# A change to a kernel

A Trainium2 kernel in raw Bass. Each change is traced through the code before it is run; then its result is given, and at the end why.

## The inputs

From the reference program:

~~~python
D_MODEL = 2048
BATCH = 1
SEQ = 256
DEPTH = 1
HEAD_DIM = 128
N_HEADS_TOTAL = D_MODEL // HEAD_DIM
N_HEADS_A = N_HEADS_TOTAL // 2
N_HEADS_B = N_HEADS_TOTAL - N_HEADS_A
DIFF_QK_DIM = HEAD_DIM // 2
WIDTH_A = N_HEADS_A * HEAD_DIM
WIDTH_B = N_HEADS_B * HEAD_DIM
MIX_WIDTH = WIDTH_A + WIDTH_B
IN_PROJ_WIDTH = 3 * WIDTH_A + 3 * WIDTH_B
DILATED_PATTERNS = ((128, 1), (512, 4), (2048, 16))
D_FF = -(-8 * D_MODEL // (3 * 256)) * 256
ROPE_THETA = 10000.0
RMS_EPS = 1e-6
Q_BLOCK = 128
CHUNK = 64
ROPE_THETA_2 = 500000.0
N_MEM = 256
EPS = 1e-6
MLA_HEADS = 8
MLA_NOPE = 128
MLA_ROPE = 64
MLA_V = 128
MLA_Q_LORA = 512
MLA_KV_LORA = 256
DSA_HEADS = 8
DSA_HEAD_DIM = 128
DSA_ROT = DSA_HEAD_DIM // 4
IDX_HEADS = 16
IDX_DIM = 64
IDX_ROT = IDX_DIM // 4
TOPK_MAX = 256
X_HEADS = 4
X_HEAD_DIM = 128
D_FF_2 = 4 * D_MODEL
MIX_WIDTH_2 = MLA_HEADS * MLA_V + DSA_HEADS * DSA_HEAD_DIM
D_IN = int(sum(IN_SPLITS))
_drawn_inputs = setup_inputs
def setup_inputs(seed=0):
    out = dict(first_inputs(seed))
    for name, value in second_inputs(seed + 1).items():
        if name != "x":
            out[name + "_2"] = value
    return out
def setup_inputs(seed=0):
    import zlib
    import numpy as np
    out = dict(_drawn_inputs(seed))
    spreads = {}
    factors = {'g_out_a': 2.715,
     'lambda_q1': 2.81,
     'lambda_k1': 8.0,
     'lambda_q2': 8.0,
     'g_subln_b': 3.432,
     'g_mix_2': 2.994,
     'g_cq_2': 8.0,
     'g_ckv_2': 8.0,
     'g_cross_2': 8.0,
     'g_mem_2': 8.0,
     'g_mlp_2': 9.739,
     'g_final_2': 7.868}
    for name, (base, spread) in spreads.items():
        noise = np.random.default_rng([zlib.crc32(name.encode()), seed]).standard_normal(out[name].shape)
        drawn = base * np.exp(spread * noise) if base else spread * noise
        out[name] = __import__('jax').numpy.asarray(drawn.astype(out[name].dtype))
    for name, factor in factors.items():
        out[name] = (out[name] * factor).astype(out[name].dtype)
    return out
~~~

## The kernel

This version passes the check below. Parts that the changes do not touch are left out, as marked.

~~~python
import numpy as np
import concourse.bass as bass
from concourse import mybir
F32 = mybir.dt.float32
F32R = mybir.dt.float32r
I32 = mybir.dt.int32
ALU = mybir.AluOpType
ACT = mybir.ActivationFunctionType
AX = mybir.AxisListType.X
P = 128
S = 256
MT = S // P
D = 2048
KD = D // P
DFF1, DFF2 = 5632, 8192
IN1, IN2 = 6144, 5008
BANK = 512
RAW, SPLIT = 8, 4
TILE = 1024
# ... lines 20 to 25 left out
KB = 1024
# ... lines 27 to 36 left out
O_CQ, O_CKV, O_KR, O_QD, O_KD, O_VD, O_QI, O_KI, O_WI = 0, 512, 768, 832, 1856, 2880, 3904, 4928, 4992
# ... lines 38 to 54 left out
    def __init__(self, sem, step=1):
        self.sem, self.step, self.n, self.values, self.counted = sem, step, 0, {}, False
    def next(self, *name):
        self.n += self.step
        self.values[name] = self.n
        return self.sem, self.step
    def at(self, *name):
        return self.sem, self.values[name] if self.counted else 1
# ... lines 63 to 69 left out
def build(nc, a, out):
# ... lines 71 to 77 left out
    def sb(name, region, off, shape, dt=F32):
        start, size = plan[region]
        n = 4 * int(np.prod(shape))
        assert off + n <= size, (name, off, n, size)
        return nc.alloc_sbuf_tensor_at(name, [P] + list(shape), dt, offset=start + off)
# ... lines 83 to 88 left out
    acc = [sb(f"ada_acc{i}", "acc", 8 * KB * i, [D]) for i in range(2)]
# ... lines 90 to 101 left out
    gsc = small("gain_cols", [KD])
    trig = small("trig", [2, MT, NROT])
    one = small("one", [1])
    mhalf = small("minus_half", [16])
    sil = small("silu_c", [KD])
# ... lines 107 to 120 left out
    x_T = sb("x_T", "h", 16 * KB, [KD, S])
    rope_a = [sb("rope_t", "rope", 0, [TILE])] + [sb(f"rope_u{i}", "rope", 4 * KB + 2 * KB * i, [512]) for i in range(2)]
    gate_row = sb("gate_row", "big", 50 * KB, [D])
    diag = {2: sb("diag2", "h", 8 * KB, [KD, P])}
    bias_row = sb("gate_bias", "rope", 0, [D])
    gain_row = sb("gate_gain_rows", "acc", 0, [D])
# ... lines 127 to 130 left out
    up_lo = [sb(f"up_low_part{i}", "acc", 8 * KB * i, [4, S]) for i in range(2)]
    up_sum = [sb(f"up_sum{i}", "acc", 8 * KB * i + 4 * KB, [4, S]) for i in range(2)]
# ... lines 133 to 137 left out
    gated = sb("gated_first_half", "acc", 0, [MT, TILE])
    x_junk = [sb(f"x_junk{m}", "big", (24 + 4 * m) * KB, [TILE]) for m in range(MT)]
    out_junk = [sb(f"out_junk{m}", "acc", (8 + 4 * m) * KB, [TILE]) for m in range(MT)]
# ... lines 141 to 148 left out
    sil_t = sb("silu_tmp", "h", 11 * KB, [KD])
# ... lines 150 to 154 left out
    mem_hi = sb("mem_hi", "big", 24 * KB, [KD, S], F32R)
    mem_lo = sb("mem_lo", "big", 40 * KB, [KD, S], F32R)
# ... lines 157 to 159 left out
    pj = sb("proj_2", "big", 0, [MT, IN2])
    qiT = sb("q_idx_T", "big", 40 * KB, [8, P])
    rel = [sb("idx_relu0", "big", 44 * KB, [4, S]), sb("idx_relu1", "acc", 0, [4, S])]
    cq_hi = sb("cq_hi", "big", 48 * KB, [6, S], F32R)
    cq_lo = sb("cq_lo", "big", 54 * KB, [6, S], F32R)
    cq_junk = sb("cq_junk", "rope", 0, [512])
# ... lines 166 to 173 stand in the diff
    mla_k0 = sb("mla_k0", "rope", 0, [MT, 512])
    mla_v0 = sb("mla_v0", "rope", 4 * KB, [MT, 512])
    KM = [mla_k0[:, :, :], pj[:, :, O_QD + 512:O_QD + 1024]]
    VM = [mla_v0[:, :, :], pj[:, :, O_KD + 512:O_KD + 1024]]
    QM = [pj[:, :, O_VD:O_VD + 512], pj[:, :, O_VD + 512:O_VD + 1024]]
    qr = sb("mla_q_rope", "big", 60 * KB, [MT, 8, 64])
    qrT = sb("q_rope_T", "acc", 8 * KB, [2, S])
    kept_o = sb("dsa_0_o_T", "big", 60 * KB, [4, S])
    work2 = [sb(f"w2_{n}", region, o * KB, [TILE]) for n, region, o in (("qT", "big", 40), ("kT", "big", 44), ("s0", "acc", 0), ("s1", "big", 48))]
# ... lines 183 to 188 left out
    g_row = sb("g_final_rows", "acc", 0, [D])
    ps = nc.alloc_psum_tensor("ps", [P, 8, BANK], F32)
# ... lines 191 to 193 left out
    def col_tiles(w, nk, c0, width=BANK):
        n0 = len(weights)
        for j in range(nk // 2):
            rows = w[2 * j * P:(2 * j + 2) * P, c0:c0 + width]
            weights.append((rows.rearrange("(k p) n -> p k n", p=P), width))
        return n0
    def row_tiles(w, *orders):
        n0 = len(weights)
        for half, order in enumerate(orders):
            for kt in order:
                weights.append((w[kt * P:(kt + 1) * P, half * TILE:(half + 1) * TILE], 0))
        return n0
    N_KC = col_tiles(a["w_k_cross_2"][0], KD, 0)
    N_VC = col_tiles(a["w_v_cross_2"][0], KD, 0)
# ... lines 208 to 212 left out
    for col in WIN_C[3:]:
        col_tiles(a["w_in"][0], KD, col)
    MIX_ORDER = [*range(8, 16), *range(8)]
    N_WO = row_tiles(a["w_out"][0], MIX_ORDER, MIX_ORDER)
    N_GATE, N_UP1 = [], []
    for i in range(DFF1 // BANK):
        N_GATE.append(col_tiles(a["w_gate"][0], KD, i * BANK))
        N_UP1.append(col_tiles(a["w_up"][0], KD, i * BANK))
    N_D1 = row_tiles(a["w_down"][0], range(DFF1 // P), range(DFF1 // P))
    W2_C = [O_QI, O_CKV, O_QI + 512, O_CQ, O_QD, O_KD, O_VD, O_QD + 512, O_KD + 512, O_VD + 512]
    CKR, KIW = O_QD - O_CKV, IN2 - O_KI
    w_also = {}
    SLOTS2 = []
    def slot_2(kind, i, w, nk, c0, width=BANK):
        SLOTS2.append((kind, i, len(weights), nk, width))
        col_tiles(w, nk, c0, width)
    def in2_slot(s):
        slot_2("in2", s, a["w_in_2"][0], KD, W2_C[s], CKR if s == 1 else BANK)
        if s == 1:
            for n in range(len(weights) - 8, len(weights)):
                j = n - len(weights) + 8
                w_also[n] = (a["w_in_2"][0][2 * j * P:(2 * j + 2) * P, O_KI:IN2].rearrange("(k p) n -> p k n", p=P), CKR)
# ... lines 235 to 238 left out
        slot_2("kvb", i, a["w_kvb_2"][0], 2, BANK * i)
    for i in range(4):
        slot_2("qb", i, a["w_qb_2"][0], 4, 384 * i, 384)
    for s in range(5, 10):
        in2_slot(s)
    N_W2 = SLOTS2[0][2]
    N_WO2 = row_tiles(a["w_out_2"][0], range(KD), range(KD))
    BEAT2 = N_W2 + 24
    slot2_at = {n0 - BEAT2: x for x, (_, _, n0, _, _) in enumerate(SLOTS2)}
    slot2_of = {n - BEAT2: x for x, (_, _, n0, nk, _) in enumerate(SLOTS2) for n in range(n0, n0 + nk // 2)}
    IN2_X = {i: x for x, (kind, i, _, _, _) in enumerate(SLOTS2) if kind == "in2"}
    QB_X = {i: x for x, (kind, i, _, _, _) in enumerate(SLOTS2) if kind == "qb"}
    QX_ORDER = [(0, 0), (0, 1), (1, 0), (0, 2), (0, 3), (1, 1), (1, 2), (1, 3)]
# ... lines 252 to 254 left out
    N_OX = row_tiles(a["w_o_cross_2"][0], range(4), range(4))
    N_UP2 = [col_tiles(a["w_up_2"][0], KD, i * BANK) for i in range(DFF2 // BANK)]
    N_D2 = row_tiles(a["w_down_2"][0], range(DFF2 // P), range(DFF2 // P))
    N_END = len(weights)
    ADA = [(None, c, kt) for c in range(4) for kt in range(KD)]
    ADA += [(part, kt, half) for part in range(2, 6) for kt in range(KD) for half in range(2)]
    PART_AT = {part: 32 * part for part in range(2, 6)}
    ACC_OF = (0, None, 1, 1, 0, 1)
# ... lines 263 to 314 left out
    def signal(name, step=1):
        signals.append(Signal(nc.alloc_semaphore(name), step))
        return signals[-1]
    s_raw = [signal(f"s_raw{r}", 16) for r in range(RAW)]
    s_parc, s_park, s_parl, s_par, s_parg, s_mem, s_x, s_gfin, s_out = (signal(n, 16) for n in ("s_par_c", "s_par_k", "s_par_l", "s_par", "s_par_g", "s_mem", "s_x", "s_gfin", "s_out"))
    s_hi, s_lo, s_mm, s_ada = (signal(n) for n in ("s_hi", "s_lo", "s_mm", "s_ada"))
    s_srch, s_srcl = signal("s_src_hi"), signal("s_src_lo")
    s_v, s_a, s_g = signal("s_vector_own"), signal("s_scalar_own"), signal("s_pool_own")
    s_vec2, s_half, s_one, s_ones, s_ct, s_c, s_colt, s_cols, s_sile, s_sil1, s_lam, s_lame, s_ang, s_trig = (
        signal(n) for n in ("s_vec2_zeroed", "s_minus_half", "s_one", "s_ones", "s_c_transposed", "s_c", "s_cols_transposed", "s_cols", "s_silu_exp", "s_silu",
                            "s_lambda_sums", "s_lambda_exp", "s_angles", "s_trig"))
    s_adat, s_mod, s_gsc = signal("s_ada_sums"), signal("s_mod"), signal("s_gain")
    s_sqs, s_rsq, s_nx, s_nxa = (signal(n) for n in ("s_squares", "s_root", "s_rows_v", "s_rows_a"))
    s_memt, s_memh, s_meml = signal("s_mem_transposed"), signal("s_mem_hi"), signal("s_mem_lo")
    s_xt, s_xe = signal("s_x_transposed"), signal("s_x_copied")
    s_nt, s_hh, s_hf, s_hl = signal("s_norm_transposed"), signal("s_h_hi"), signal("s_h_full"), signal("s_h_lo")
    s_post, s_kxt, s_kxc = signal("s_slot_copied"), signal("s_cross_k_transposed"), signal("s_cross_k_copied")
    s_rope = signal("s_rope")
    s_qkt, s_qke, s_sc, s_ng, s_ex, s_pr, s_pt, s_pe, s_o, s_ov, s_oa = (
        signal(n) for n in ("s_qk_transposed", "s_qk_copied", "s_scores", "s_maxima", "s_exps", "s_weights", "s_p_transposed",
                            "s_p_copied", "s_pv", "s_out_vector", "s_out_scalar"))
    s_diag, s_gbt, s_gbe = signal("s_gate_diagonal"), signal("s_gate_spread"), signal("s_gate_copied")
    s_bias, s_gbv, s_grow = signal("s_bias_added"), signal("s_gate_done"), signal("s_gate_rows_loaded", 16)
    s_mixt, s_mixa, s_mixv = signal("s_mix_transposed"), signal("s_mix_copied_a"), signal("s_mix_copied_v")
    s_y, s_yf, s_xa, s_half0 = signal("s_rows_done"), signal("s_rows_read"), signal("s_x_added"), signal("s_first_half_read")
# ... lines 340 to 346 stand in the diff
    s_kept = signal("s_dsa_0_kept")
    s_oxh, s_oxl = signal("s_cross_o_hi"), signal("s_cross_o_lo")
    s_fin, s_fina = signal("s_final_rows"), signal("s_final_rows_a")
    def two(f):
        return [f(i, m) for i in range(4) for m in range(MT)]
    units = []
    for g in range(4):
        QT, KT = (w[:, :].rearrange("p (u n) -> p u n", u=4) for w in work1[:2])
        qk = lambda base, g=g: [(mu * S + m * P, proj[:, m, base + 512 * mu + P * g:base + 512 * mu + P * (g + 1)]) for mu in range(2) for m in range(MT)]
        units.append(dict(
            name=f"B{g}", p=1, par=g % 2, diff=True, normed=True, nkts=(1, 2), scale=64 ** -0.5, buf=work1, q=qk(3072), k=qk(4096),
            pairs=[[(QT[64 * e:64 * e + 64, mu, :], KT[64 * e:64 * e + 64, mu, :])] for e in range(2) for mu in range(2)],
# ... lines 359 to 361 left out
    for g in range(2):
        QT, KT = (w[:, :].rearrange("p (u n) -> p u n", u=4) for w in work1[:2])
        qk = lambda base, g=g: two(lambda i, m: (i * S + m * P, proj[:, m, base + (4 * g + i) * P:base + (4 * g + i + 1) * P]))
        units.append(dict(
            name=f"A{g}", p=1, par=g, diff=False, normed=True, nkts=(1, 2), scale=128 ** -0.5, buf=work1, q=qk(0), k=qk(1024),
            pairs=[[(QT[:, i, :], KT[:, i, :])] for i in range(4)],
# ... lines 368 to 370 left out
    QT2, KT2 = (w[:, :].rearrange("p (u n) -> p u n", u=4) for w in work2[:2])
    for g in range(2):
        qk = lambda base, g=g: two(lambda i, m: (i * S + m * P, pj[:, m, base + (4 * g + i) * P:base + (4 * g + i + 1) * P]))
        units.append(dict(
            name=f"D{g}", p=1, par=g, diff=False, normed=False, nkts=(1, 2), scale=128 ** -0.5, buf=work2, q=qk(O_QD), k=qk(O_KD),
            pairs=[[(QT2[:, i, :], KT2[:, i, :])] for i in range(4)],
            v=lambda i, kt, g=g: pj[:, kt, O_VD + (4 * g + i) * P:O_VD + (4 * g + i + 1) * P],
            mask=lambda t: selb[:, t, 0:(t + 1) * P]))
    for g in range(2):
        qrv = qr[:, :, :, :].rearrange("p m h n -> p m (h n)")
        units.append(dict(
            name=f"M{g}", p=1, par=g, diff=False, normed=False, nkts=(1, 2), scale=192 ** -0.5, buf=work2,
# ... lines 383 to 389 stand in the diff
    CROSS = [dict(name=f"X{g}", g=g, bank=4 + 2 * g, scale=128 ** -0.5, qT=b[0], pT=(b[1], b[0]), sc=b[2:]) for g, b in enumerate((work2, work3))]
    mix_col = lambda k: k * P if k < 8 else 3072 + 512 * (k % 2) + P * ((k - 8) // 2)
    MIX_KTS = {"B0": range(8, 12), "B1": range(12, 16), "A0": range(0, 4), "A1": range(4, 8)}
    def mix_parts(kt):
        return (h_hi[:, kt, :], h_lo[:, kt, :]) if kt < 8 else (mixb_hi[:, kt - 8, :], mixb_lo[:, kt - 8, :])
    def mix_bank_parts(key, b):
        k = MIX_KTS[key][2 * b]
        both = (h_hi[:, k:k + 2, :], h_lo[:, k:k + 2, :]) if k < 8 else (mixb_hi[:, k - 8:k - 6, :], mixb_lo[:, k - 8:k - 6, :])
        return [part.rearrange("p k n -> p (k n)") for part in both]
    def mix2_parts(kt, n=1):
        src, k = (mix0, kt) if kt < 4 else (mix1, kt - 4) if kt < 8 else ((h_hi, h_lo), kt)
        return [part[:, k:k + n, :].rearrange("p k n -> p (k n)") for part in src]
# ... lines 402 to 408 left out
    def up_half(i, a, c0):
        b = UP_BANKS[i % 2][2 * a]
        return ps[:, b:b + 2, c0:c0 + S]
# ... lines 412 to 416 left out
    def pair_of(u, t):
        b0 = 4 * u["p"] + 2 * t
        return ps[:, b0:b0 + 2, :]
    ROWS2 = [(0, "g_pre_attn"), (16, "g_pre_ffn"), (32, "g_mix_2"), (48, "g_cross_2"), (64, "g_mem_2"), (80, "g_mlp_2"),
             (96, "g_cq_2"), (100, "g_ckv_2"), (102, "g_post_ffn"), (118, "g_out_a"), (119, "g_subln_b")]
    def load_rows2(queue, signal, row, name):
        n = a[name].shape[1] // P
        queue.dma_start(vec2[row:row + n, :], a[name].rearrange("o (k n) -> (o k) n", n=P)).then_inc(*signal.next())
    def sync_program(Y):
# ... lines 426 to 429 left out
        for f, (kind, i) in enumerate(fetches):
# ... lines 431 to 441 left out
            if kind == "w":
                src, width = weights[i]
                dst = raw[r][:, 0:2 * width].rearrange("p (k n) -> p k n", k=src.shape[1]) if width else raw[r][:, :]
                if i in w_also:
                    also, c0 = w_also[i]
                    Y.dma_start(dst[:, :, c0:width], also).then_inc(*s_raw[r].next(f))
                    dst = dst[:, :, 0:c0]
            elif i < 64:
                _, c, kt = ADA[i]
                src = a["w_ada"][0][kt * P:(kt + 1) * P, 0:2 * D].rearrange("p (t n) -> p t n", t=2)[:, :, c * BANK:(c + 1) * BANK]
                dst = raw[r][:, :].rearrange("p (t n) -> p t n", t=2)
            else:
                part, kt, half = ADA[i]
                src = a["w_ada"][0][kt * P:(kt + 1) * P, part * D + half * TILE:part * D + (half + 1) * TILE]
                dst = raw[r][:, :]
            Y.dma_start(dst, src).then_inc(*s_raw[r].next(f))
# ... lines 458 to 461 left out
        for b in range(2):
            for c in range(2):
                Y.wait_ge(*(s_fin.at(1, 1, b) if c else s_fina.at(1, b)))
                c0 = c * TILE + b * BANK
                Y.dma_start(out[0, P:S, c0:c0 + BANK], x[:, 1, c0:c0 + BANK]).then_inc(*s_out.next(1, c, b))
# ... lines 467 to 471 left out
        for row, name in ROWS2[5:]:
# ... lines 473 to 493 left out
        def own(ins):
            ins.then_inc(*s_g.next())
            G.wait_ge(*s_g.now())
# ... lines 497 to 533 left out
    def tensor_program(T):
        def transposes(bank, items):
            for col, src in items:
                ins = T.transpose(ps[:, bank + col // BANK, col % BANK:col % BANK + P], src, ident[:, :])
            return ins
# ... lines 539 to 542 left out
        def col_tile(n, j, nk, b0, hi, lo, between=None):
# ... lines 544 to 555 left out
        def half_tile(name, n, half, hi, lo, ms, first, last, columns=(0, 1)):
# ... lines 557 to 562 left out
        def row_ends(name, n0, nk, parts, between=None, ready=None, in_pieces=False):
# ... lines 564 to 578 left out
        def ring_stage(name, n0, nk, hook, in_pieces=False):
# ... lines 580 to 599 left out
        def ada_sums(part, bank, quarters=(0, 1, 2, 3)):
            for q in quarters:
                if q == 0:
                    T.wait_ge(*s_ada.at(PART_AT[part] + 31))
                for k in range(4 * q, 4 * q + 4):
                    ins = T.matmul(ps[:, bank, k:k + 1], acc[ACC_OF[part]][:, k * P:(k + 1) * P], one[:, :], start=True, stop=True)
                if q == 3:
                    ins.then_inc(*s_adat.next(part))
        def ada_block_sums(c, q):
# ... lines 609 to 611 left out
            for b in (2 * q, 2 * q + 1):
                col = ps[:, 6 + c % 2, b:b + 1]
                c_b = slice((c % 2) * TILE + b * P, (c % 2) * TILE + (b + 1) * P)
                T.matmul(col, acc[0][:, c_b], one[:, :], start=True, stop=False)
                ins = T.matmul(col, acc[1][:, c_b], one[:, :], start=False, stop=True)
# ... lines 617 to 623 left out
        def unit_qr(u):
            T.wait_ge(*s_qke.at(u["name"], "q"))
            transposes(4 * u["p"], u["qr"]).then_inc(*s_qkt.next(u["name"], "r"))
        def unit_scores(u):
            T.wait_ge(*s_qke.at(u["name"], "done"))
            for t in range(MT):
                nk = u["nkts"][t] * P
                for i in range(4):
                    dst = pair_of(u, t)[:, i // 2, (i % 2) * nk:(i % 2 + 1) * nk]
                    ps_ = u["pairs"][i]
# ... lines 634 to 639 stand in the diff
            for t in range(MT):
                nk = u["nkts"][t] * P
                T.wait_ge(*s_pr.at(u["name"], t))
                for kt in range(u["nkts"][t]):
                    for i in range(n_out):
                        c0 = i * step * nk + kt * P
                        ins = T.transpose(pair_of(u, t)[:, kt, i * P:(i + 1) * P], sc[t][:, c0:c0 + P], ident[:, :])
                ins.then_inc(*s_pt.next(u["name"], t))
        def unit_pv(u):
            n_out = 2 if u["diff"] else 4
            for t in range(MT):
                T.wait_ge(*s_pe.at(u["name"], t))
                nkt = u["nkts"][t]
                pT = u["buf"][1 - t][:, :].rearrange("p (k n) -> p k n", k=2)
                for i in range(n_out):
                    for kt in range(nkt):
                        ins = T.matmul(pair_of(u, t)[:, 0, i * P:(i + 1) * P], pT[:, kt, i * P:(i + 1) * P], u["v"](i, kt),
                                       start=kt == 0, stop=kt == nkt - 1)
                ins.then_inc(*s_o.next(u["name"], t))
        def unit_pv_turned(u):
            b0 = 4 * u["p"]
            for t in range(MT):
                T.wait_ge(*s_pe.at(u["name"], t))
                pT = u["buf"][1 - t][:, :].rearrange("p (k n) -> p k n", k=2)
                for i in range(4):
                    c0 = (i % 2) * S + t * P
                    for kt in range(t + 1):
                        ins = T.matmul(ps[:, b0 + i // 2, c0:c0 + P], u["v"](i, kt), pT[:, kt, i * P:(i + 1) * P], start=kt == 0, stop=kt == t)
            ins.then_inc(*s_o.next(u["name"]))
        def unit_step(u, step):
            if step == 0:
                unit_qk(u)
# ... lines 672 to 678 stand in the diff
                (unit_pv if u["normed"] else unit_pv_turned)(u)
        def block_unit(name, t):
            if t == STARTS[name]:
                if name == "B0":
# ... lines 683 to 711 left out
        for n in range(40):
# ... lines 713 to 717 left out
            if n < 8:
                T.wait_ge(*s_meml.at(max(n, 1)))
                col_tile(n, n, KD, 0, mem_hi, mem_lo, between)
            elif n < 16:
                col_tile(n, n - 8, KD, 2, mem_hi, mem_lo, between)
            else:
# ... lines 724 to 728 left out
                col_tile(n, j, KD, 2 * s, h_hi, h_lo, between)
# ... lines 730 to 806 left out
        def ffn_transposes(m, pairs):
            for j in pairs:
                for k in range(2):
                    for r in (range(MT) if m == "both" else (m,)):
                        c0 = k * S + r * P if m == "both" else k * P
# ... lines 812 to 843 left out
        def gate_sums(r):
            for i in range(2):
                c = (2 * r + i) * BANK
                ins = T.matmul(ps[:, 6 + i, :], ones_sq[:, :], acc[ACC_OF[5]][:, c:c + BANK], start=True, stop=True)
            return ins
        def hidden(src, bank):
            return transposes(bank, [(c * S + m * P, src[:, m, c * P:(c + 1) * P]) for c in range(4) for m in range(MT)])
        for i in range(DFF1 // BANK):
            for j in range(8):
# ... lines 853 to 858 left out
                col_tile(N_GATE[i] + j, j, KD, 0, h_hi, h_lo)
# ... lines 860 to 864 left out
            for j in range(8):
                if j == 0 and i:
                    T.wait_ge(*s_um.at(i - 1))
                col_tile(N_UP1[i] + j, j, KD, 2, h_hi, h_lo)
# ... lines 869 to 897 left out
        x_transposes(H_W2, 2, 1)
        x_transposes(H_W2, 3, 0)
        x_transposes(H_W2, 3, 1)
        def latents(kind):
# ... lines 902 to 918 stand in the diff
                transposes(4, [(i * P, pj[:, m, O_QI + i * P:O_QI + (i + 1) * P]) for i in range(8)]).then_inc(*s_qit.next(m))
            if b in (2, 4, 6, 8):
                g = b // 2 - 1
                T.wait_ge(*s_qie.at(m))
                if g:
                    T.wait_ge(*s_ixr.at(m, g - 1))
                for i in range(4):
                    half = slice(64 * (i % 2), 64 * (i % 2) + 64)
                    ins = T.matmul(ps[:, 6 + i % 2, (i // 2) * S:(i // 2) * S + nk], qiT[half, 2 * g + i // 2, :], kiT[half, 0:nk],
                                   start=True, stop=True)
                ins.then_inc(*s_ixs.next(m, g))
        def heads_2(name, t):
# ... lines 931 to 937 stand in the diff
                else:
                    T.wait_ge(*(s_kept.at() if name == "D1" else s_mixv.at(2, BEFORE2[name], 1)))
                if name == "M1":
                    T.wait_ge(*s_post.at("b2", QB_X[3]))
                T.wait_ge(*(s_rope.at("mla", int(name[1]), 1) if name[0] == "M" else s_rope.at("kd", int(name[1]), 1)))
            if step == 8 and name[0] == "D":
                T.wait_ge(*s_post.at("b2", IN2_X[6 if name == "D0" else 9]))
# ... lines 945 to 955 stand in the diff
                indexer(m, t - IDX_STARTS[m])
            for name in STARTS2:
                heads_2(name, t)
        for t in range(-24, N_WO2 - BEAT2):
# ... lines 960 to 974 left out
        for c in range(28):
            n, idx = N_WO2 + c, c % 16
# ... lines 977 to 992 left out
        row_ends("mix", N_WO2, KD, out2_parts)
        def quad_tile(n, half, j, between):
            T.wait_ge(*s_lo.at(n))
            wh, wl = whi[n % SPLIT], wlo[n % SPLIT]
            for kk in range(4):
                k, c = 4 * j + kk, slice(kk * S, (kk + 1) * S)
                for m in range(MT):
                    c_m = slice(m * P, (m + 1) * P)
                    ins = products(ps[:, 6 * half + m, 0:S], h_hi[:, k, c_m], h_lo[:, k, c_m], wh[:, c], wl[:, c], k == 0, k == KD - 1)
# ... lines 1002 to 1004 left out
        def cross_q(u):
            T.wait_ge(*s_post.at("qx", u["g"]))
            transposes(u["bank"], [(i * S + m * P, qx[:, m, (2 * u["g"] + i) * P:(2 * u["g"] + i + 1) * P])
                                   for i in range(2) for m in range(MT)]).then_inc(*s_qkt.next(u["name"], "q"))
        def cross_scores(u):
            T.wait_ge(*s_qke.at(u["name"], "done"))
            for t in range(MT):
                for i in range(2):
                    ins = T.matmul(ps[:, u["bank"] + t, i * S:(i + 1) * S], u["qT"][:, i * S + t * P:i * S + (t + 1) * P], kxT[:, 2 * u["g"] + i, :],
                                   start=True, stop=True)
                ins.then_inc(*s_sc.next(u["name"], t))
        def cross_p(u, t):
            T.wait_ge(*s_pr.at(u["name"], t))
            transposes(u["bank"] + t, [((2 * kt + i) * P, u["sc"][t][:, i * S + kt * P:i * S + (kt + 1) * P])
# ... lines 1019 to 1093 left out
    def scalar_program(A):
# ... lines 1095 to 1105 left out
        def post(b0, dst, width, *name):
            A.activation(dst, ps[:, b0:b0 + 2, 0:width], ACT.Copy).then_inc(*s_post.next(*name))
        def h_group(i, g, pairs, gain, shift, xT=None, halves=(0, 1)):
# ... lines 1109 to 1159 left out
        def unit_step(u, step):
            name, b0 = u["name"], 4 * u["p"]
            QT, KT, sc0, sc1 = u["buf"]
            if step == 1:
                last = "r" if "qr" in u else "k" if u["k"] else "q"
                A.wait_ge(*s_qkt.at(name, "q"))
                A.activation(QT[:, :].rearrange("p (b n) -> p b n", b=2), ps[:, b0:b0 + 2, :], ACT.Copy).then_inc(*s_qke.next(name, "done" if last == "q" else "q"))
                if u["k"]:
                    A.wait_ge(*s_qkt.at(name, "k"))
                    A.activation(KT[:, :].rearrange("p (b n) -> p b n", b=2), ps[:, b0 + 2:b0 + 4, :], ACT.Copy).then_inc(*s_qke.next(name, "done" if last == "k" else "k"))
                if last == "r":
                    A.wait_ge(*s_qkt.at(name, "r"))
                    A.activation(qrT[:, :, :].rearrange("p j n -> p (j n)"), ps[:, b0, :], ACT.Copy).then_inc(*s_qke.next(name, "done"))
# ... lines 1173 to 1181 left out
            elif step == 7:
                n_out = 2 if u["diff"] else 4
                for t in range(MT):
                    nkt = u["nkts"][t]
                    A.wait_ge(*s_pt.at(name, t))
                    A.activation((KT, QT)[t][:, :].rearrange("p (k n) -> p k n", k=2)[:, 0:nkt, 0:n_out * P],
                                 pair_of(u, t)[:, 0:nkt, 0:n_out * P], ACT.Copy).then_inc(*s_pe.next(name, t))
# ... lines 1189 to 1210 left out
        for row, name in ROWS2[:5]:
# ... lines 1212 to 1335 left out
        nk = DFF1 // P
# ... lines 1337 to 1352 left out
        def post_2(x):
# ... lines 1354 to 1362 left out
            else:
                g, c0 = i // 2, 2 * P * (i % 2)
# ... lines 1365 to 1382 left out
        def latent_square(m, i):
            c0, w = ((O_CQ, 512), (O_CKV, 256))[i]
# ... lines 1385 to 1393 left out
        def mix2_hi(key):
            if key == "D0":
                A.wait_ge(*s_kept.at())
                A.wait_ge(*s_mm.at(N_WO2 - 1))
# ... lines 1398 to 1433 left out
        for c in range(29):
            ahead(min(N_WO2 + c + 3, N_WO2 + 31))
            if c == 0:
                A.wait_ge(*s_mm.at(N_WO2 - 1))
# ... lines 1438 to 1443 left out
        def cross_post(u):
            A.wait_ge(*s_mm.at(N_QX + (4, 7)[u["g"]]))
            c0 = 2 * u["g"] * P
            scaled_post(6 * u["g"], qx[:, :, c0:c0 + 2 * P], 2 * P, "cross", "qx", u["g"])
        def cross_q(u):
            A.wait_ge(*s_qkt.at(u["name"], "q"))
            A.activation(u["qT"][:, 0:2 * S], ps[:, u["bank"], :], ACT.Copy).then_inc(*s_qke.next(u["name"], "done"))
# ... lines 1451 to 1456 left out
        def cross_p(u, t):
            A.wait_ge(*s_pt.at(u["name"], t))
            A.activation(u["pT"][t][:, 0:4 * P], ps[:, u["bank"] + t, :], ACT.Copy).then_inc(*s_pe.next(u["name"], t))
        def cross_o(u):
            A.wait_ge(*s_o.at(u["name"], 1))
            A.activation(ox_hi[:, 2 * u["g"]:2 * u["g"] + 2, :].rearrange("p k n -> p (k n)"), ps[:, u["bank"], :], ACT.Copy).then_inc(*s_oxh.next(u["g"]))
# ... lines 1463 to 1522 left out
        nk = DFF2 // P
# ... lines 1524 to 1548 left out
    def vector_program(V):
# ... lines 1550 to 1555 left out
        def ada(i):
            part, kt, half = ADA[i]
            f = ada_fetch[i]
            V.wait_ge(*s_raw[f % RAW].at(f))
            dst = acc[ACC_OF[part]][:, half * TILE:(half + 1) * TILE]
            src, c = raw[f % RAW][:, :], sil[:, kt:kt + 1]
            if kt == 0:
                V.wait_ge(*(s_adat.at("in", 3) if part in (2, 4) else s_adat.at(2) if part == 3 else s_adat.at("ffn", 1)))
                V.tensor_scalar(dst, src, c, None, ALU.mult).then_inc(*s_ada.next(i))
            else:
                V.wait_ge(*s_ada.at(i - 2))
                V.scalar_tensor_tensor(dst, src, c, dst, ALU.mult, ALU.add).then_inc(*s_ada.next(i))
        def ada_block(i):
# ... lines 1569 to 1571 left out
            dst, src, w = acc[kt % 2][:, (c % 2) * TILE:(c % 2 + 1) * TILE], raw[f % RAW][:, :], sil[:, kt:kt + 1]
            if kt < 2:
                if c > 1:
                    V.wait_ge(*s_adat.at("in", c - 2))
                V.tensor_scalar(dst, src, w, None, ALU.mult).then_inc(*s_ada.next(i))
            else:
                V.wait_ge(*s_ada.at(i - 2))
                V.scalar_tensor_tensor(dst, src, w, dst, ALU.mult, ALU.add).then_inc(*s_ada.next(i))
# ... lines 1580 to 1586 left out
        def first_gain(c):
            V.wait_ge(*s_adat.at("in", c))
            bank, k = 6 + c % 2, 4 * c
# ... lines 1590 to 1593 left out
        def own(ins):
            ins.then_inc(*s_v.next())
            V.wait_ge(*s_v.now())
        def modulation(part, bank):
            V.wait_ge(*s_adat.at(part))
            V.tensor_tensor(mod[:, part * 16:part * 16 + 16], ps[:, bank, 0:KD], cols[:, C_BADA + part * 16:C_BADA + part * 16 + 16], ALU.add).then_inc(*s_mod.next(part))
        def gate_diagonal(part, gcol, step):
            if step == 0:
                V.wait_ge(*s_mod.at(part))
                own(V.tensor_tensor(gsc[:, :], mod[:, part * 16:part * 16 + 16], cols[:, gcol:gcol + 16], ALU.mult))
            else:
                V.tensor_tensor(diag[part][:, :, :], ident[:, :].unsqueeze(1).to_broadcast([P, KD, P]),
                                gsc[:, :].unsqueeze(2).to_broadcast([P, KD, P]), ALU.mult).then_inc(*s_diag.next(part))
        def h_group(i, g, pairs, gain_, shift, xT=None):
# ... lines 1608 to 1648 left out
        def gate_first(name, m, dst):
# ... lines 1650 to 1652 left out
            V.tensor_tensor(in_banks(dst), y_half(name, m, 0), in_banks(gate_row[:, 0:TILE]), ALU.mult).then_inc(*s_half0.next(name, m))
# ... lines 1654 to 1681 left out
        def unit_step(u, step):
            name, scale = u["name"], u["scale"]
            sc01 = u["buf"][2:]
            if step in (2, 3):
                t = step - 2
                nk = u["nkts"][t] * P
                c = nm[u["par"]][:, 4 * t:4 * t + 4]
                s_ps = pair_of(u, t)[:, :, 0:2 * nk].rearrange("p b (u n) -> p b u n", u=2)
                flat = sc01[t][:, 0:4 * nk]
                sc4 = flat.rearrange("p (b u n) -> p b u n", b=2, u=2)
                V.wait_ge(*s_sc.at(name, t))
# ... lines 1693 to 1698 left out
            elif step == 5:
                for t in range(MT):
                    nk = u["nkts"][t] * P
# ... lines 1702 to 1716 left out
            elif step == 10 and u["normed"] and not u["diff"]:
                factors = sq2[:, root_slots(u)]
                for t in range(MT):
                    V.wait_ge(*s_rsq.at(name))
                    V.tensor_tensor(u["out"](t), pair_of(u, t)[:, 0, :].rearrange("p (h n) -> p h n", h=4),
# ... lines 1722 to 1728 left out
        def rotate(view, heads, half, rot, *name):
            for m in range(MT):
                for step in range(5):
# ... lines 1732 to 1747 stand in the diff
        V.wait_ge(*s_sile.at())
        own(V.tensor_scalar(sil_t[:, :], sil_t[:, :], 1.0, None, ALU.add))
        own(V.reciprocal(sil_t[:, :], sil_t[:, :]))
# ... lines 1751 to 1761 left out
        for c in range(2):
# ... lines 1763 to 1768 left out
            src, dst = ang[:, :, :], angr[:, c, :, :]
            for piece in (PI_A, PI_B, PI_C):
                own(V.scalar_tensor_tensor(dst, rnd[:, :, :], -piece, src, ALU.mult, ALU.add))
                src = dst
            if c == 0:
                own(V.tensor_scalar(dst, dst, np.pi / 2, None, ALU.add))
            V.tensor_scalar(dst, dst, 3.1415925, -3.1415925, ALU.min, ALU.max).then_inc(*s_ang.next(*(() if c else (0,))))
# ... lines 1776 to 1808 left out
        def rope_columns(c0, n, m, half, rot, *name):
            view = proj[:, m, c0:c0 + n].rearrange("p (h n) -> p h n", n=2 * half)
# ... lines 1811 to 1824 left out
        for t in range(24, 96):
# ... lines 1826 to 1832 left out
            for part, c0, start in (("Bq", 3072, 26), ("Bk", 4096, 33)):
                if 0 <= t - start < MT:
                    if t == start:
                        V.wait_ge(*s_post.at("in", 1 if part == "Bq" else 3))
# ... lines 1837 to 1880 left out
        for i in range(DFF1 // BANK):
            for j in range(8):
# ... lines 1883 to 1887 left out
                if i == 5 and j == 4:
                    V.wait_ge(*s_grow.at())
                    V.wait_ge(*s_ada.at(191))
                    V.tensor_tensor(acc[1][0:1, :], acc[1][0:1, :], bias_row[0:1, :], ALU.add).then_inc(*s_bias.next())
# ... lines 1892 to 1908 left out
        nk = DFF1 // P
# ... lines 1910 to 1942 left out
        def latents(i, kind):
            for m in range(MT):
                c0, w = ((O_CQ, 512), (O_CKV, 256))[i]
                V.wait_ge(*s_rsq.at("latent", m, i))
                V.tensor_scalar(pj[:, m, c0:c0 + w], pj[:, m, c0:c0 + w], sq2[:, 2 * m + i:2 * m + i + 1], None, ALU.mult).then_inc(*s_ltv.next(m, kind))
        def latents_lo(kind):
            for b, blocks in enumerate([(4, 5)] if kind == "kv" else [(0, 1), (2, 3)]):
                V.wait_ge(*s_lth.at(kind, b))
                for k in blocks:
# ... lines 1952 to 1965 stand in the diff
            part = qr[:, m, 4 * g:4 * g + 4, :]
            for step in range(5):
                rope_step(part, part, 4, 32, R_MLA, m, rope_c, step, "mla", g, m)
        def mix2_lo(key):
            for b in range(2):
                hi, lo = mix2_parts(MIX2_KTS[key][2 * b], 2)
                V.wait_ge(*s_mixa.at(2, key, b))
                V.tensor_tensor(lo, mix2_from(key, b), r32(hi), ALU.subtract).then_inc(*s_mixv.next(2, key, b))
        def block_2(t):
            if t == -6:
# ... lines 1976 to 1995 stand in the diff
            for m in range(MT):
                indexer(m, t - IDX_STARTS[m])
            if t == 12:
# ... lines 1999 to 2015 left out
        for t in range(-24, N_WO2 - BEAT2):
# ... lines 2017 to 2021 left out
        for c in range(30):
            low(min(N_WO2 + c + 2, N_WO2 + 31))
            block_2(N_WO2 + c - BEAT2)
            if c in (17, 18):
                x_add(2, "mix", c - 17, 0, N_WO2, KD)
            if c in (23, 25):
                h_group(H_QX, (c - 23) // 2, X_BANKS[H_QX], g_cross, None)
        x_add(2, "mix", 0, 1, N_WO2, KD)
        low(N_QX)
        x_add(2, "mix", 1, 1, N_WO2, KD)
        def cross_max(u, t):
            sc, c = u["sc"][t][:, 0:2 * S], nm[u["g"]][:, 2 * t:2 * t + 2]
            V.wait_ge(*s_sc.at(u["name"], t))
            own(V.tensor_copy(sc, ps[:, u["bank"] + t, :]))
# ... lines 2036 to 2043 left out
        def cross_o(u):
            V.wait_ge(*s_oxh.at(u["g"]))
            hi, lo = (part[:, 2 * u["g"]:2 * u["g"] + 2, :].rearrange("p k n -> p (k n)") for part in (ox_hi, ox_lo))
            V.tensor_tensor(lo, ps[:, u["bank"], :], r32(hi), ALU.subtract).then_inc(*s_oxl.next(u["g"]))
# ... lines 2048 to 2106 left out
        nk = DFF2 // P
# ... lines 2108 to 2121 left out
        for b in range(2):
            cols_b, bank = last_piece(b)
            V.wait_ge(*(s_mm.at(N_END - 1) if b else s_y.at("mlp", 1)))
            V.tensor_tensor(cols_b, cols_b, bank, ALU.add).then_inc(*s_xa.next(4, 1, 1, b))
# ... lines 2126 to 2158 left out
~~~

## The check

Each version is built for the chip and then run in the instruction-level simulator with its race detector on. The run must end, and the outputs must be finite and agree with the reference within bounds. A version can fail by a data race, a semaphore race, a deadlock, NaN or inf, wrong values, a read of memory that it has not written, or a refusal by the build. The simulator fills memory that was never written with NaN and refuses most reads of bytes that still belong to an earlier tile. The race detector takes semaphore waits and drains, with what follows from them, as order. Queue order serves between TensorE's matmuls and transposes, except in the row-tile case below; on another engine it does not order a compute instruction's write after an earlier compute instruction's read, whatever the distance. It also counts as data races, when nothing orders them, two engines on one PSUM bank and 32-partition quadrant, reads included; two matmuls from different row tiles of one tiling mode into one bank and quadrant; and two Pool instructions in which different Q7 cores both read or both write the same 16 partitions, the cores being counted from each operand's start partition. A wait on an engine's compute instruction covers its earlier compute instructions. Most reads of SBUF or PSUM bytes last written under another tensor's name are refused, padding included.

## Change 1, to the kernel above

~~~diff
--- before.py
+++ after.py
@@ -166,8 +166,7 @@
     score = sb("score", "acc", 4 * KB, [S])
     kept = sb("score_left", "acc", 5 * KB, [S])
     rope_c = [sb("rope_t2", "acc", 6 * KB, [256])] + [sb(f"rope_v{i}", "acc", 7 * KB + KB // 2 * i, [128]) for i in range(2)]
-    pad = sb("padded_keys", "acc", 8 * KB, [MT, 2, P])
-    krT = sb("k_rope_T", "acc", 10 * KB, [2, S])
+    krT = sb("k_rope_T", "acc", 10 * KB, [S])
     kiT = sb("k_idx_T", "acc", 12 * KB, [S])
     twin = sb("keys_twice", "acc", 13 * KB, [MT, 2, 64])
     selb = sb("selection", "acc", 14 * KB, [MT, S])
@@ -340,7 +339,6 @@
     s_ge, s_gm, s_um, s_hidt, s_hide = (signal(n) for n in ("s_gate_exp", "s_gate_product", "s_up_product", "s_hidden_transposed", "s_hidden_copied"))
     s_upr, s_ups, s_uph = signal("s_up_low_part"), signal("s_up_sum"), signal("s_up_squared")
     s_rdg, s_rsp, s_rrow = signal("s_root_diagonals"), signal("s_root_spread"), signal("s_root_rows")
-    s_padv, s_padt, s_padc = signal("s_padded"), signal("s_padded_transposed"), signal("s_padded_copied")
     s_twv, s_twt, s_twc = signal("s_keys_twice"), signal("s_keys_transposed"), signal("s_keys_copied")
     s_qit, s_qie, s_ixs, s_ixr, s_ixv = (signal(n) for n in ("s_idx_q_transposed", "s_idx_q_copied", "s_idx_scores", "s_idx_relu", "s_idx_summed"))
     s_ltv, s_ltt, s_lth, s_ltl = (signal(n) for n in ("s_latents", "s_latents_transposed", "s_latents_hi", "s_latents_lo"))
@@ -383,7 +381,7 @@
             q=two(lambda i, m, g=g: (i * S + m * P, QM[g][:, m, i * P:(i + 1) * P])),
             k=two(lambda i, m, g=g: (i * S + m * P, KM[g][:, m, i * P:(i + 1) * P])),
             qr=[(j * S + m * P, qrv[:, m, (2 * g + j) * P:(2 * g + j + 1) * P]) for j in range(2) for m in range(MT)],
-            pairs=[[(QT2[:, i, :], KT2[:, i, :]), (qrT[:, i // 2, :], krT[:, i % 2, :])] for i in range(4)],
+            pairs=[[(QT2[:, i, :], KT2[:, i, :]), (qrT[64 * (i % 2):64 * (i % 2) + 64, i // 2, :], krT[64 * (i % 2):64 * (i % 2) + 64, :])] for i in range(4)],
             v=lambda i, kt, g=g: VM[g][:, kt, i * P:(i + 1) * P],
             mask=lambda t: chunk[:, P:S] if t == 0 else chunk[:, :]))
     U = {u["name"]: u for u in units}
@@ -634,6 +632,17 @@
                     for n, (q, k) in enumerate(ps_):
                         ins = T.matmul(dst, q[:, t * P:(t + 1) * P], k[:, 0:nk], start=n == 0, stop=n == len(ps_) - 1)
                 ins.then_inc(*s_sc.next(u["name"], t))
+        def unit_scores_rope(u):
+            T.wait_ge(*s_qke.at(u["name"], "done"))
+            for e in range(2):
+                for part in range(2):
+                    for t in range(MT):
+                        nk = u["nkts"][t] * P
+                        for i in (e, 2 + e):
+                            q, k = u["pairs"][i][part]
+                            ins = T.matmul(pair_of(u, t)[:, i // 2, e * nk:(e + 1) * nk], q[:, t * P:(t + 1) * P], k[:, 0:nk], start=part == 0, stop=part == 1)
+                        if e and part:
+                            ins.then_inc(*s_sc.next(u["name"], t))
         def unit_p(u):
             sc = u["buf"][2:]
             n_out, step = (2, 2) if u["diff"] else (4, 1)
@@ -672,7 +681,7 @@
             elif step == 1 and "qr" in u:
                 unit_qr(u)
             elif step == 2:
-                unit_scores(u)
+                (unit_scores_rope if "qr" in u else unit_scores)(u)
             elif step == 6:
                 unit_p(u)
             elif step == 8:
@@ -902,17 +911,14 @@
             bank, blocks = (4, (4, 5)) if kind == "kv" else (4, range(4))
             T.wait_ge(*s_ltv.at(1, kind))
             transposes(bank, [(k * S + m * P, pj[:, m, kt * P:(kt + 1) * P]) for k, kt in enumerate(blocks) for m in range(MT)]).then_inc(*s_ltt.next(kind))
-        def padded(name, bank):
-            T.wait_ge(*s_padv.at(name))
-            transposes(bank, [(e * S + m * P, pad[:, m, e, :]) for e in range(2) for m in range(MT)]).then_inc(*s_padt.next(name))
-        def keys_twice():
-            T.wait_ge(*s_twv.at())
-            transposes(6, [(m * P, twin[:, m, :, :].rearrange("p e n -> p (e n)")) for m in range(MT)]).then_inc(*s_twt.next())
+        def keys_twice(name, bank):
+            T.wait_ge(*s_twv.at(name))
+            transposes(bank, [(m * P, twin[:, m, :, :].rearrange("p e n -> p (e n)")) for m in range(MT)]).then_inc(*s_twt.next(name))
         def indexer(m, b):
             nk = (m + 1) * P
             if b == 0:
                 if m == 0:
-                    T.wait_ge(*s_twc.at())
+                    T.wait_ge(*s_twc.at("ki"))
                     T.wait_ge(*s_rope.at("qi", 1))
                 else:
                     T.wait_ge(*s_ltl.at("q", 1))
@@ -931,7 +937,7 @@
             step = t - STARTS2[name]
             if step == 0:
                 if name == "M0":
-                    T.wait_ge(*s_padc.at("kr"))
+                    T.wait_ge(*s_twc.at("kr"))
                     T.wait_ge(*s_ixr.at(1, 3))
                     T.wait_ge(*s_ixv.at(1, 3))
                     T.wait_ge(*s_post.at("b2", QB_X[1]))
@@ -945,11 +951,11 @@
             unit_step(U[name], step)
         def block_2(t):
             if t == -4:
-                padded("kr", 5)
+                keys_twice("kr", 5)
             if t == -2:
                 latents("kv")
             if t == 1:
-                keys_twice()
+                keys_twice("ki", 6)
             if t == 13:
                 latents("q")
             for m in range(MT):
@@ -1732,16 +1738,6 @@
                     rope_step(view(m), view(m), heads, half, rot, m, rope_c, step, *name, m)
         def cut(c0, heads, n, width):
             return lambda m: pj[:, m, c0:c0 + heads * n].rearrange("p (h n) -> p h n", h=heads)[:, :, 0:width]
-        def padded(c0, name, step, dst=None, bank=None):
-            if step == 0:
-                own(V.memset(pad[:, :, :, :], 0.0))
-                for m in range(MT):
-                    V.tensor_copy(pad[:, m, 0, 0:64], pj[:, m, c0:c0 + 64])
-                    ins = V.tensor_copy(pad[:, m, 1, 64:128], pj[:, m, c0:c0 + 64])
-                ins.then_inc(*s_padv.next(name))
-            else:
-                V.wait_ge(*s_padt.at(name))
-                V.tensor_copy(dst[:, :, :].rearrange("p e n -> p (e n)"), ps[:, bank, :]).then_inc(*s_padc.next(name))
         V.memset(one[:, :], 1.0).then_inc(*s_one.next())
         V.wait_ge(*s_ct.at())
         V.tensor_copy(cols[:, 0:16], ps[:, 7, 0:16]).then_inc(*s_c.next())
@@ -1952,14 +1948,13 @@
                     ins = V.scalar_tensor_tensor(cq_lo[:, k, :], ps[:, 4 + b, (k % 2) * S:(k % 2 + 1) * S], cols[:, C_GCQ + k:C_GCQ + k + 1],
                                                  r32(cq_hi[:, k, :]), ALU.mult, ALU.subtract)
                 ins.then_inc(*s_ltl.next(kind, b))
-        def keys_twice(step):
-            if step == 0:
-                for e in range(2):
-                    ins = V.tensor_copy(twin[:, :, e, :], pj[:, :, O_KI:O_KI + 64])
-                ins.then_inc(*s_twv.next())
-            else:
-                V.wait_ge(*s_twt.at())
-                V.tensor_copy(kiT[:, :], ps[:, 6, 0:S]).then_inc(*s_twc.next())
+        def keys_twice(name, c0):
+            for e in range(2):
+                ins = V.tensor_copy(twin[:, :, e, :], pj[:, :, c0:c0 + 64])
+            ins.then_inc(*s_twv.next(name))
+        def keys_copied(name, dst, bank):
+            V.wait_ge(*s_twt.at(name))
+            V.tensor_copy(dst[:, :], ps[:, bank, 0:S]).then_inc(*s_twc.next(name))
         def mla_rope(g, m):
             if m == 0:
                 V.wait_ge(*s_post.at("b2", QB_X[2 * g + 1]))
@@ -1976,20 +1971,20 @@
                 V.wait_ge(*s_post.at("b2", IN2_X[1]))
                 rotate(cut(O_KR, 1, 64, 64), 1, 32, R_MLA, "kr")
             if t == -5:
-                padded(O_KR, "kr", 0)
+                keys_twice("kr", O_KR)
             if t == -4:
                 latents(1, "kv")
             if t == -3:
-                padded(O_KR, "kr", 1, krT, 5)
+                keys_copied("kr", krT, 5)
                 rotate(cut(O_KI, 1, 64, 16), 1, 8, R_IDX, "ki")
             if t == -1:
-                keys_twice(0)
+                keys_twice("ki", O_KI)
                 latents_lo("kv")
             if t == 1:
                 V.wait_ge(*s_post.at("b2", IN2_X[2]))
                 rotate(cut(O_QI, 16, 64, 16), 16, 8, R_IDX, "qi")
             if t == 2:
-                keys_twice(1)
+                keys_copied("ki", kiT, 6)
                 for m in range(MT):
                     ins = V.tensor_scalar(wi[:, m, :], pj[:, m, O_WI:O_WI + 16], 16 ** -0.5 * 64 ** -0.5, None, ALU.mult)
                 own(ins)
~~~

### Trace

1. Hunks in order.
 - Allocation: `pad` (acc 8 to 10 KB) goes, and `krT` shrinks from `[2, S]` to `[S]` at acc 10 KB.
 - Signals: `s_padv`, `s_padt`, `s_padc` go.
 - M units: the rope pair now slices `qrT` and `krT` to 64 partitions starting at 0 or 64.
 - Tensor: new `unit_scores_rope`, chosen at step 2 when `"qr" in u`. `padded` becomes `keys_twice("kr", 5)`, and `keys_twice("ki", 6)` gets names. The waits become `s_twc.at("ki")` and `s_twc.at("kr")`.
 - Vector: `padded` is removed. `keys_twice(name, c0)` and `keys_copied(name, dst, bank)` run at t = -5, -3, -1, 2.

2. Space and overlap. `krT` is 256 * 4 = 1 KB, acc 10 to 11 KB. `qrT` is 2 * 256 * 4 = 2 KB, acc 8 to 10 KB. `kiT` is at 12 KB, and `twin` is 2 * 2 * 64 * 4 = 1 KB at 13 to 14 KB, with `selb` from 14 KB. Nothing grows and no live pair overlaps.

3. Are the bytes of `twin` free at t = -5, four beats earlier than before? The older name there is `acc[1]` (8 to 16 KB), of the first block; `up_sum1` and `out_junk1` (12 to 16 KB) are used later. At t = -6 Vector does `V.wait_ge(*s_post.at("b2", IN2_X[1]))`. That post is a Scalar instruction made from W2 matmuls, which follow the first block's FFN. The wait covers Scalar's earlier instructions, and the Tensor work behind that post too. The exact place of the `out_junk` write is in left-out lines. The earlier write to `acc[1]` is ordered.

4. Reuse of `twin`. The kr copies at t = -5 increment `s_twv`; Tensor at t = -4 waits for it and transposes into bank 5. Vector at t = -3 waits `s_twt.at("kr")`, then copies. The ki copies at t = -1 overwrite `twin` after that wait, so the write after Tensor's read and after Vector's own earlier write are both ordered. Each signal is incremented kr first, then ki, on one engine: values 1 and 2 on `s_twv`, `s_twt` and `s_twc`. No wait can be met by another increment.

5. The removed `own(V.memset(pad...))` also held a wait that covered Vector's earlier work. Which accesses relied on it? First, the scratch `rope_c`: rotate "kr" at t = -6 reads it, and rotate "ki" at t = -3 rewrites it. A write after an earlier read on Vector needs a wait. In t = -3, `keys_copied("kr", krT, 5)` stands before the rotate and waits for `s_twt`. Tensor had waited for `s_twv` from a copy issued after rotate "kr". The chain closes through Tensor.

6. Second, the read after write: rotate "kr" writes `pj[:, m, O_KR:O_KR+64]`, and the t = -5 copies read it with no printed wait between. The Trainium skill's VectorE page says a same-engine read right behind its writer can be stale, and that a semaphore or one intervening Vector op removes this. The two calls sit in different beats of the loop at 2016, whose body is left out; `rope_step` and its last step's wait are also left out. The ki path has the same shape, rotate at -3 and copy at -1, but it has two beats between and here there is one. The closing `low` call of a beat cannot be seen for this loop, though the next loop prints `low(...)` before `block_2(...)`. This stays a residual risk, not a shown fault.

7. Bank 5. Tensor's transposes at t = -4 now write columns 0 to 255 only: `(m * P, ...)` for m = 0, 1. Vector reads `ps[:, 5, 0:S]`, exactly those. The next printed writer of bank 5 is the indexer's transposes `transposes(4, [...range(8)])`, which wait `s_twc.at("ki")` at m = 0. That Vector instruction is later than the bank 5 read. `latents("kv")` has two blocks times 256 columns, bank 4 alone. For ki, bank 6 is as it was.

8. Contents. `twin` row m holds the 64 key values twice. Its transpose has partitions 0 to 63 and 64 to 127 both equal to the key transpose, columns m*128 on. `qrT` block j comes from heads 4g+2j and 4g+2j+1, 64 columns each, so head i lies in block i // 2 at partitions 64 * (i % 2). The new slices take exactly that with the same start partition for both operands, a legal row tile. The zero half of the old padded keys is no longer needed. The values agree.

9. `unit_scores_rope` by hand. e = 0, part 0: t = 0 has nk = 128; i = 0 writes bank b0 columns 0:128 and i = 2 writes bank b0+1 columns 0:128. t = 1 has nk = 256 and writes b0+2 and b0+3 columns 0:256. All use K = 128 with start True. Part 1: the same four destinations, row tile 0, start False, stop True. e = 1 repeats at columns nk:2nk for i = 1, 3, the last part in row tile 64. The destination equals the old `(i % 2) * nk`. The last columns reach 512, one bank.

10. Does a start clear an open group? A start clears written bits for the whole bank. In e = 0 each bank has one group, closed in part 1 before e = 1 starts in that bank. The cleared bits belong to finished sums, and the data stays. No partial sum is lost.

11. Row tiles in one bank: tile 0 writes b0 in e = 0, and tile 64 writes b0 in e = 1. The PSUM page of the Trainium skill says different row tiles may not be in one bank at once. Between them stand four full-height matmuls, one of them into that same bank. Each uses all rows, so its mode is not the 64-row one, and queue order places tile 0 before it and tile 64 after it. Adjacent 64-row matmuls always share a tile: four of tile 0, then four full, then four of tile 64. The transitive order holds provided the detector follows it through the full matmul.

12. Hand-over to Vector. With e = part = 1, t = 0 increments `s_sc` after i = 3, then t = 1. Every matmul for t = 0 is earlier, and the TensorE page says matmuls finish in program order. Vector then reads b0 and b0+1 while Tensor writes b0+2 and b0+3: no bank shared. The next writes into b0, b0+2 and b0+3, in `unit_p`, wait `s_pr`; b0+1 is next written in `unit_pv_turned`, behind `s_pe`.

13. M0 and M1 reads of `krT`. M0 step 0 waits `s_twc.at("kr")`, and M1 follows on the same engine. `qrT` is written by Scalar before `s_qke "done"`, which `unit_scores_rope` waits for. No printed line still names `pad`, `s_padv`, `s_padt` or `s_padc`.

14. Weighing. No fault is shown in printed lines. The riskiest new access is tile 64's write to a bank that tile 0 wrote, closed by the full-height `part == 0` matmuls of e = 1 between them. Second is the copy of `pj` one beat after the rotation. If either fails it would be a data race. The forecast is a pass.

Verdict before the run: it passes the check (chance of passing: 75 in 100).

### Result

The version failed with a data race.

~~~text
PsumBankConflict: PSUM bank conflict (core 0): PE WRITE(ps) and the earlier PE WRITE(ps) both use PSUM bank 4, partitions 0-31, and nothing orders them: the earlier instruction is PE instruction #6265 and engine PE is only synchronized with PE instructions through #6248. PSUM collision: two Tensor Engine matmuls from different row tiles (stationary operands at SBUF partitions 0 and 64, tiling mode 64x128) write the same PSUM bank quadrant (partitions 0-127 and 0-127) without ordering. The PE array runs different row tiles of one tiling mode concurrently; on trn2 this is NRT error 1004 (PSUM_COLLISION) at 4 or more fp32 columns per matmul and silently wrong sums at 1-2 columns.
Prior Instruction I-7278 :  PE Matmult out=[dt.float32@ps_set+2048:[[4096, 128], [1, 128]]] in=[dt.float32@k_rope_T_167_set:[[256, 64], [1, 128]], dt.float32@q_rope_T_174_set:[[512, 64], [1, 128]]] start_tensor_calc=False stop_tensor_calc=True tile_size=(64, 128) tile_position=(0, 0) 
Current Instruction I-7286 :  PE Matmult out=[dt.float32@ps_set+2176:[[4096, 128], [1, 128]]] in=[dt.float32@k_rope_T_167_set+16384:[[256, 64], [1, 128]], dt.float32@q_rope_T_174_set+32768:[[512, 64], [1, 128]]] start_tensor_calc=False stop_tensor_calc=True tile_size=(64, 128) tile_position=(64, 0) 
~~~

## Trying a fix

The message sets I-7278 (row tile 0, `ps` offset 2048: bank 4, column 0) against I-7286 (row tile 64, offset 2176: same bank, column 128). With b0 = 4 they are heads 0 and 1 at t = 0, part 1 of `unit_scores_rope`. Eight instructions apart: four tile-0 matmuls, then four full-height ones. Step 11 let the latter order the tiles, but queue order does not serve across row tiles of one tiling mode in one bank and quadrant: PE is synchronized only through #6248, before #6265. The change's 64-row slices in `pairs` set it off. A repair needs a completion wait on all tile-0 matmuls before tile 64. Separate banks would reorder heads downstream; an own signal leaves the layout alone. The indexer's and B units' two tiles already use separate banks.

~~~diff
--- before.py
+++ after.py
@@ -341,4 +341,5 @@
     s_rdg, s_rsp, s_rrow = signal("s_root_diagonals"), signal("s_root_spread"), signal("s_root_rows")
     s_twv, s_twt, s_twc = signal("s_keys_twice"), signal("s_keys_transposed"), signal("s_keys_copied")
+    s_tile0 = signal("s_rope_scores_tile_0")
     s_qit, s_qie, s_ixs, s_ixr, s_ixv = (signal(n) for n in ("s_idx_q_transposed", "s_idx_q_copied", "s_idx_scores", "s_idx_relu", "s_idx_summed"))
     s_ltv, s_ltt, s_lth, s_ltl = (signal(n) for n in ("s_latents", "s_latents_transposed", "s_latents_hi", "s_latents_lo"))
@@ -637,4 +638,6 @@
             for e in range(2):
                 for part in range(2):
+                    if e and part:
+                        T.wait_ge(*s_tile0.at(u["name"]))
                     for t in range(MT):
                         nk = u["nkts"][t] * P
@@ -644,4 +647,6 @@
                         if e and part:
                             ins.then_inc(*s_sc.next(u["name"], t))
+                    if part and not e:
+                        ins.then_inc(*s_tile0.next(u["name"]))
         def unit_p(u):
             sc = u["buf"][2:]
~~~

The last tile-0 matmul increments `s_tile0`; its wait covers the three before it, and stands ahead of all four tile-64 matmuls. M0 counts to 1 and M1 to 2, and M1's increment follows M0's wait on the same engine, so neither a deadlock nor a semaphore race arises. One semaphore is added where the change removed three. M1's tile 0 follows M0's tile 64 through `s_sc` and Vector. A fault hidden later, in the outputs of M0 or M1, remains possible but unlikely. Chance of passing: 88 in 100.

The patched version passed the check.

The run confirms that a wait on `s_tile0` between the two row tiles removes the conflict, in the simulator and not on a chip. It cures the fault: tile 64's matmuls now wait until tile 0's have completed, and the 64-row slices stay. A wait is not the only repair, though the try said that a repair needs one: the choice of heads for each bank could be changed instead, so that each bank serves one row tile.

## Why change 1 failed

The deciding rule is the check's own: queue order between TensorE matmuls fails across row tiles of one tiling mode that write one PSUM bank and quadrant. The kernel before the change was protected by its zero-padded keys, which made the rope matmuls full-height, with no row tiles here.

The PSUM page of the Trainium skill makes concurrent writes from different row tiles of one tiling mode into one bank and quadrant a real error. Whether the full-height matmuls between prevent that on a chip is unclear (not run).

The trace in hindsight. Step 11 found the right pair and the right four matmuls between, then closed it with "The transitive order holds provided the detector follows it through the full matmul." That proviso was assumed, and the message refutes it: the detector finds nothing that orders the two writes, although the full-height matmuls stand between them. The stated check excepts row tiles from queue order without mention of a full-height matmul in between, and `unit_scores_rope` had no wait between its e passes. Step 14 then used the same matmuls as the closing line; its "No fault is shown in printed lines." is false, since the loops of `unit_scores_rope` and the slices in `pairs` are printed.

Printed code showed a safer pattern. The indexer writes bank `6 + i % 2` from `half = slice(64 * (i % 2), ...)`, and the B units list `for e in range(2) for mu in range(2)`, so `i // 2` equals e. Setting the M slices beside these would have shown the mismatch between `i % 2` and `i // 2`.

Step 6's residual risk did not materialise: the patched version keeps the same copy after the rotation and passes. The bank and column counts of steps 9 and 10 agree with the code.

To carry over. When a change splits a contraction into row tiles, list for each PSUM bank and 32-partition quadrant the start partitions of the SBUF operands of every matmul that writes it. If two row tiles of one tiling mode meet there, and no semaphore wait or drain, with what follows from it, orders the later write after the earlier one, count it as a conflict in this check, even with full-height matmuls in between.
